# A change to a kernel

A Trainium2 kernel in raw Bass. Each change is traced through the code before it is run; then its result is given, and at the end why.

## The inputs

From the reference program:

~~~python
D_MODEL = 1024
BATCH = 1
SEQ = 512
DEPTH = 2
D_MIX = D_MODEL
D_CONV = D_MIX // 2
CONV_WIDTH = 31
CONV_PAD = CONV_WIDTH // 2
HEAD_DIM = 64
N_Q_HEADS = (D_MIX - D_CONV) // HEAD_DIM
N_KV_HEADS = 2
GQA_GROUP = N_Q_HEADS // N_KV_HEADS
D_ATTN = N_Q_HEADS * HEAD_DIM
D_KV = N_KV_HEADS * HEAD_DIM
D_IN = 2 * D_CONV + D_ATTN + 2 * D_KV
WINDOW = 128
BLOCK = 128
D_FF = 2816
EPS = 1e-6
kernel_name = "hybrid_conformer_conv_swa_alibi_macaron"
_drawn_inputs = setup_inputs
def setup_inputs(seed: int = 0) -> dict:
    key = jax.random.key(seed)
    ks = jax.random.split(key, 24)
    f32 = jnp.float32
    def nrm(k, shape, scale):
        return jax.random.normal(k, shape, f32) * scale
    def gain(k, shape):
        return 1.0 + 0.02 * jax.random.normal(k, shape, f32)
    return {
        "x": jax.random.normal(ks[0], (BATCH, SEQ, D_MODEL), f32),
        "ffn1_norm": gain(ks[1], (DEPTH, D_MODEL)),
        "ffn1_w_gate": nrm(ks[2], (DEPTH, D_MODEL, D_FF), D_MODEL ** -0.5),
        "ffn1_w_up": nrm(ks[3], (DEPTH, D_MODEL, D_FF), D_MODEL ** -0.5),
        "ffn1_w_down": nrm(ks[4], (DEPTH, D_FF, D_MODEL), D_FF ** -0.5),
        "mix_norm": gain(ks[5], (DEPTH, D_MODEL)),
        "w_in": nrm(ks[6], (DEPTH, D_MODEL, D_IN), D_MODEL ** -0.5),
        "conv_w": nrm(ks[7], (DEPTH, CONV_WIDTH, D_CONV), CONV_WIDTH ** -0.5),
        "conv_b": nrm(ks[8], (DEPTH, D_CONV), 0.01),
        "conv_ln_g": gain(ks[9], (DEPTH, D_CONV)),
        "conv_ln_b": nrm(ks[10], (DEPTH, D_CONV), 0.01),
        "attn_sink": nrm(ks[11], (DEPTH, N_Q_HEADS), 0.5),
        "out_norm_conv": gain(ks[12], (DEPTH, D_CONV)),
        "out_norm_attn": gain(ks[13], (DEPTH, D_ATTN)),
        "w_out": nrm(ks[14], (DEPTH, D_MIX, D_MODEL), D_MIX ** -0.5),
        "ffn2_norm": gain(ks[15], (DEPTH, D_MODEL)),
        "ffn2_w_gate": nrm(ks[16], (DEPTH, D_MODEL, D_FF), D_MODEL ** -0.5),
        "ffn2_w_up": nrm(ks[17], (DEPTH, D_MODEL, D_FF), D_MODEL ** -0.5),
        "ffn2_w_down": nrm(ks[18], (DEPTH, D_FF, D_MODEL), D_FF ** -0.5),
        "final_norm": gain(ks[19], (D_MODEL,)),
    }
def setup_inputs(seed=0):
    import zlib
    import numpy as np
    out = dict(_drawn_inputs(seed))
    spreads = {}
    factors = {'ffn1_norm': 4.496,
     'conv_b': 3.895,
     'conv_ln_g': 12.707,
     'conv_ln_b': 27.69,
     'out_norm_conv': 18.704,
     'out_norm_attn': 16.702,
     'ffn2_norm': 7.03,
     'final_norm': 8.002}
    for name, (base, spread) in spreads.items():
        noise = np.random.default_rng([zlib.crc32(name.encode()), seed]).standard_normal(out[name].shape)
        drawn = base * np.exp(spread * noise) if base else spread * noise
        out[name] = __import__('jax').numpy.asarray(drawn.astype(out[name].dtype))
    for name, factor in factors.items():
        out[name] = (out[name] * factor).astype(out[name].dtype)
    return out
~~~

## The kernel

This version passes the check below. Parts that the changes do not touch are left out, as marked.

~~~python
import math
from contextlib import ExitStack
import numpy as np
import concourse.bass as bass
from concourse import mybir
P = 128
D_MODEL, SEQ, DEPTH, D_FF = 1024, 512, 2, 2816
D_CONV, CONV_WIDTH, HEAD_DIM = 512, 31, 64
N_Q_HEADS, N_KV_HEADS = 8, 2
GROUP = N_Q_HEADS // N_KV_HEADS
CONV_PAD = CONV_WIDTH // 2
EPS = 1e-6
MASKED = 1e30
ND = D_MODEL // P
NF = D_FF // P
NC = D_CONV // P
NB = SEQ // P
RING = 4
LINE = 64
BANKS = 4
# ... lines 21 to 30 left out
FFN_SLOTS, MIX_SLOTS = 2 * NF + 4 * ND, 24
LAYER_SLOTS = 2 * FFN_SLOTS + MIX_SLOTS
FFN_TURNS, MIX_TURNS = 2 * NF, 24
LAYER_TURNS = 2 * FFN_TURNS + MIX_TURNS
OUT_A_TURN, OUT_C_TURN = 16, 24
SCALED = [t for t, name in enumerate(IN_TILES) if name[0] in "gkq"]
assert LAYER_SLOTS % RING == 0 and LAYER_TURNS % BANKS == 0
STATS = ["ffn1", "mix", "mean", "var", "attn", "conv", "ffn2"]
ROOTS = ["ffn1", "mix", "var", "attn", "conv", "ffn2"]
BY_TOKEN = ["var", "attn", "conv"]
G_MIX, G_FFN2, G_NEXT = 0, 8, 16
CONV_W = 24
# ... lines 43 to 58 left out
N_GROUPS = 2 * NB
N_UNITS = N_GROUPS * GROUP
UNITS = [(g, c) for g in range(N_GROUPS) for c in range(GROUP)]
# ... lines 62 to 69 left out
def attention_turns():
    turns = [("scores", *unit) for unit in UNITS[:LEAD]]
    for u, unit in enumerate(UNITS):
        turns.append(("turned", *unit))
        if u + LEAD < N_UNITS:
            turns.append(("scores", *UNITS[u + LEAD]))
        if u in SPREAD_AT:
            turns.append(("spread", SPREAD_AT.index(u), 0))
# ... lines 78 to 85 left out
V_TAPS = 21
P_TAPS = CONV_WIDTH - V_TAPS
V_ADDS = V_TAPS - 1
V_ORDER = ([(0, t) for t in range(1, 10)]
           + [tap for t in range(1, 12) for tap in ((1, t), (0, 9 + t))]
           + [(1, t) for t in range(12, 16)]
           + [tap for t in range(1, 6) for tap in ((2, t), (1, 15 + t))]
           + [(2, t) for t in range(6, 12)]
           + [tap for t in range(1, 10) for tap in ((3, t), (2, 11 + t))]
           + [(3, t) for t in range(10, 21)])
V_NO = {tap: n for n, tap in enumerate(V_ORDER)}
MERGE_BEFORE = {(1, 12): 0, (2, 9): 1}
FIRST_TAP_AT = {1: 0, 3: 1, 7: 2, 10: 3}
V_SPREAD = [0, 3, 5, 6, 6, 7, 5, 6, 5, 4, 4, 4, 2, 1]
P_SPREAD = [0, 1, 3, 3, 3, 4, 4, 4, 4, 4, 4, 3, 3, 0]
ADD_SPREAD = [0, 1, 3, 3, 3, 3, 3, 3, 3, 3, 3, 2, 2, 2]
LATE_ADDS = [3, 3]
PRODUCTS = 10
LATE_TAPS = [0, 1] * 6 + [1] * 8 + [6]
assert len(V_NO) == NC * V_ADDS and sum(V_SPREAD) + 2 + sum(LATE_TAPS) == NC * V_ADDS
assert sum(P_SPREAD) == sum(ADD_SPREAD) + sum(LATE_ADDS) == NC * P_TAPS
def encoder(nc, xT, first_gain, params, w_gu, w_down, w_in, w_out, out):
    with ExitStack() as ctx:
        def sb(name, shape, dt=F32, stack=ctx, align=32):
            return stack.enter_context(nc.sbuf_tensor(name, shape, dt, align_bytes=align))
        def sem(name):
            return ctx.enter_context(nc.semaphore(name))
        zero = sb("zero", [P, 1])
        std_token = sb("std_token", [P, NB])
        rstd_token = sb("rstd_token", [P, 2, NB])
        q_scale = sb("q_scale", [P, NC])
# ... lines 117 to 121 left out
        neg_max = sb("neg_max", [P, N_GROUPS, GROUP])
        p_sum = sb("p_sum", [P, N_GROUPS, GROUP])
        sink_arg = sb("sink_arg", [P, N_GROUPS, GROUP])
        sink_exp = sb("sink_exp", [P, N_GROUPS, GROUP])
        den = sb("den", [P, N_GROUPS, GROUP])
        r_den = sb("r_den", [P, N_GROUPS, GROUP])
        ones = sb("ones", [P, P])
        ones_r = sb("ones_r", [P, P], F32R)
        x = sb("x", [P, ND, SEQ], align=LINE)
        xs_hi = sb("xs_hi", [P, ND, SEQ], F32R)
        xs_lo = sb("xs_lo", [P, ND, SEQ], F32R)
        stage = sb("stage", [P, RING, 8 * P])
        w_hi = sb("w_hi", [P, RING, 8 * P], F32R)
        w_lo = sb("w_lo", [P, RING, 8 * P], F32R)
        work = sb("work", [P, BANKS, SEQ])
        sq = sb("sq", [P, SEQ])
        sq_sum = sb("sq_sum", [P, SEQ])
        with ExitStack() as region:
            sum_hi = sb("sum_hi", [P, SEQ], F32R, region)
            sum_lo = sb("sum_lo", [P, SEQ], F32R, region)
        pool_taps = sb("pool_taps", [P, SEQ])
        std = sb("std", [P, SEQ])
        rstd = sb("rstd", [P, SEQ])
        dist = sb("dist", [P, 3 * P])
        ident = sb("ident", [P, P])
        with ExitStack() as region:
            h_hi = sb("h_hi", [P, NF, SEQ], F32R, region)
            h_lo = sb("h_lo", [P, NF, SEQ], F32R, region)
        with ExitStack() as region:
            prob = sb("prob", [P, 2, GROUP, 3 * P], F32, region)
            pt = sb("pt", [P, PT_SLOTS, 3, GROUP, P], F32, region)
            y_conv = sb("y_conv", [P, NC, SEQ], F32, region)
            q_pair = sb("q_pair", [P, N_KV_HEADS, NC, SEQ], F32R, region)
            k_hi = sb("k_hi", [P, N_KV_HEADS, SEQ], F32R, region)
            k_lo = sb("k_lo", [P, N_KV_HEADS, SEQ], F32R, region)
            v = sb("v", [P, NB, P], F32, region)
            token_factors = sb("token_factors", [P, SEQ], F32, region)
            y_attn = sb("y_attn", [P, NC, SEQ], F32, region)
            glu = sb("glu", [P, NC, SEQ + 2 * CONV_PAD], F32, region)
# ... lines 161 to 163 left out
        channel_squares = [glu[:, c, CONV_PAD:CONV_PAD + SEQ] for c in range(NC)]
        squares = prob[:].rearrange("p a c n -> p (a c n)")[:, 0:NC * SEQ].rearrange("p (c n) -> p c n", c=NC)
# ... lines 166 to 172 left out
        with ExitStack() as region:
            result = sb("result", [P, ND, SEQ], F32, region)
            dist_int = sb("dist_int", [P, 3 * P], I32, region)
            dist_neg = sb("dist_neg", [P, 3 * P], F32, region)
        bank = [ctx.enter_context(nc.psum_tensor(f"bank{i}", [P, SEQ], F32)) for i in range(8)]
        side_bank = bank[7]
        conv_bank = [bank[2], bank[3]]
        landed = [sem(f"landed{i}") for i in range(RING)]
# ... lines 181 to 187 left out
        used = sem("used")
        half_used = sem("half_used")
# ... lines 190 to 238 left out
        pt_made = sem("pt_made")
# ... lines 240 to 245 left out
        y_split = sem("y_split")
# ... lines 247 to 261 left out
        def stat_no(l, name):
            return l * len(STATS) + STATS.index(name)
        def root_no(l, name):
            return l * len(ROOTS) + ROOTS.index(name)
        def sum_no(l, name):
            return l * 3 + ("ffn1", "mix", "ffn2").index(name)
        def spread_no(l, name):
            return l * len(BY_TOKEN) + BY_TOKEN.index(name)
        def scaled_no(l, t):
            return l * len(SCALED) + SCALED.index(t)
# ... lines 272 to 278 left out
        MIX_S, MIX_T = FFN_SLOTS, FFN_TURNS
        stat_bank = {"ffn1": side_bank, "mix": side_bank, "ffn2": side_bank, "attn": side_bank, "mean": bank[3], "var": bank[2], "conv": bank[3]}
        def square_bank(m):
            return bank[SQUARE_BANKS[(m - 1) % len(SQUARE_BANKS)]]
        def in_bank(t):
            return bank[IN_BANKS[t % BANKS]]
        def att_bank(turn, g, c):
            return bank[ATT_BANK[ATT[turn, g, c]]]
        def half(kv):
            return slice(HEAD_DIM * kv, HEAD_DIM * (kv + 1))
        V_SLOT = BANKS - 1
        block = ctx.enter_context(nc.Block())
        @block.sync
        def _(sp):
# ... lines 293 to 295 left out
            def ffn_loads(l, which, base):
                with sp.Fori(0, 2 * NF // RING) as i:
                    for j in range(RING):
                        src = w_gu[bass.ds(l, 1), which, bass.ds(i * RING + j, 1)]
# ... lines 300 to 303 left out
                with sp.Fori(0, ND) as m:
                    at = 0
# ... lines 306 to 329 left out
        def _(pool):
# ... lines 331 to 353 left out
            def ffn_steps(l, base, next_prep, last):
# ... lines 355 to 357 left out
                at = base + 2 * NF
# ... lines 359 to 370 left out
            pool.sem_inc(split, RING - 1)
# ... lines 372 to 374 left out
            for l in range(DEPTH):
# ... lines 376 to 391 left out
                def sink_args(b):
                    pool.wait_ge(scores_taken, l * N_UNITS + (b + 1) * 2 * GROUP)
# ... lines 394 to 396 left out
                def denominators(b):
                    pool.wait_ge(sink_exped, l * NB + b + 1)
                    pool.wait_ge(exped, l * N_UNITS + (b + 1) * 2 * GROUP)
# ... lines 400 to 434 left out
                for s in range(4):
                    low(l, MIX_S + 16 + s + RING, s % RING)
                    for m in (2 * s, 2 * s + 1):
                        pool.wait_ge(evicted, turn_no(l, MIX_T + OUT_A_TURN + m) + 1 + BANKS)
# ... lines 439 to 450 left out
        def _(act):
            def high(l, n, r, uses):
                act.wait_ge(landed[r], uses * 16 + 16)
                act.wait_ge(used, slot_no(l, n) + 1)
# ... lines 455 to 457 left out
            def root(l, name, by_token=False):
# ... lines 459 to 461 left out
                count = D_CONV if name in ("attn", "var", "conv") else D_MODEL
# ... lines 463 to 469 left out
            def ffn_steps(l, base, turns, name, last):
# ... lines 471 to 473 left out
                with act.Fori(0, NF // 2) as i:
                    for j in range(2):
                        f = i * 2 + j
                        high(l, base + f * 2 + RING, 2 * j, uses_of(l, base // RING + 1 + i, 0))
                        act.wait_ge(evicted, turn_no(l, turns + f * 2) + 1 + BANKS)
                        nc.scalar.activation(work[:, 2 * j, :], work[:, 2 * j, :], ACT.Silu).then_inc(silu_made, 1)
                        high(l, base + f * 2 + 1 + RING, 2 * j + 1, uses_of(l, base // RING + 1 + i, 0))
                at = base + 2 * NF
                def down(m, first, end):
                    for j in range(first, end):
                        high(l, at + m * 4 + RING + j, j, uses_of(l, at // RING + 1 + m, 0))
                with act.Fori(0, ND - 1) as m:
                    down(m, 0, RING)
                if not last:
                    down(ND - 1, 0, RING - 1)
                    square_last(prep_no(l, 1))
                    high_sum(l, "mix")
                    down(ND - 1, RING - 1, RING)
# ... lines 492 to 498 left out
            for m in range(ND):
                if m % 2 == 0:
                    act.wait_ge(x_landed[m // 2], 16)
                nc.scalar.activation(xs_hi[:, m, :], x[:, m, :], ACT.Copy,
# ... lines 503 to 518 left out
            for l in range(DEPTH):
                if l:
                    for j in range(RING - 1):
# ... lines 522 to 524 left out
                    high(l, RING - 1, RING - 1, uses_of(l, 0, 0))
                ffn_steps(l, 0, 0, "ffn1", last=False)
                def mix_high(s):
                    high(l, MIX_S + s + RING, s % RING, uses_of(l, (MIX_S + s) // RING + 1, 0))
                def tile_ready(t):
                    act.wait_ge(evicted, turn_no(l, MIX_T + t) + 1 + BANKS)
                def scaled_ready(t):
                    act.wait_ge(scaled, scaled_no(l, t) + 1)
                def gate_tanh(t):
                    scaled_ready(t)
                    nc.scalar.activation(in_bank(t)[:], in_bank(t)[:], ACT.Tanh, scale=0.5).then_inc(tanh_made, 1)
                def high_q(t, c):
                    scaled_ready(t)
                    for kv in range(N_KV_HEADS):
                        nc.scalar.activation(q_pair[half(kv), kv, c, :], in_bank(t)[half(kv), :],
                                             ACT.Copy).then_inc(qk_hi, 1)
                def double_high_k():
                    for kv in range(N_KV_HEADS):
                        act.wait_ge(qk_hi, l * N_KV_HEADS * (NC + 1) + kv + 1)
                        nc.scalar.activation(k_hi[half(1 - kv), kv, :], k_hi[half(kv), kv, :].bitcast(F32),
                                             ACT.Copy).then_inc(k_doubled, 1)
                def double_low_k(t):
                    act.wait_ge(k_low, l + 1)
                    tile_ready(t)
                    for kv in range(N_KV_HEADS):
                        nc.scalar.activation(k_lo[half(1 - kv), kv, :], k_lo[half(kv), kv, :].bitcast(F32),
                                             ACT.Copy).then_inc(k_doubled, 1)
                def high_k(t):
                    scaled_ready(t)
                    for kv in range(N_KV_HEADS):
                        nc.scalar.activation(k_hi[half(kv), kv, :], in_bank(t)[half(kv), :],
                                             ACT.Copy).then_inc(qk_hi, 1)
                def exp_scores(g, c):
# ... lines 558 to 560 left out
                    act.wait_ge(scores_taken, l * N_UNITS + g * GROUP + c + 1)
# ... lines 562 to 573 left out
                def products(first, count):
                    for n in range(first, first + count):
# ... lines 576 to 578 left out
                        at = CONV_W + c * CONV_WIDTH + V_TAPS + t
# ... lines 580 to 582 left out
                        nc.scalar.activation(to, glu[:, c, V_TAPS + t:V_TAPS + t + SEQ], ACT.Copy,
                                             scale=par[:, at:at + 1]).then_inc(tap_product, 1)
                def keep_turned(g, c):
                    n = keys_of(g // 2)[1]
                    act.wait_ge(turned, l * N_UNITS + g * GROUP + c + 1)
# ... lines 588 to 590 left out
                    nc.scalar.activation(pt[:, g % PT_SLOTS, 0:n, c, :], src, ACT.Copy).then_inc(pt_made, 1)
                def first_tap(c):
# ... lines 593 to 595 left out
                    at = CONV_W + c * CONV_WIDTH
                    nc.scalar.activation(conv_bank[c % 2][:], glu[:, c, 0:SEQ], ACT.Identity,
                                         bias=par[:, CONV_B + c:CONV_B + c + 1],
                                         scale=par[:, at:at + 1]).then_inc(first_tapped, 1)
                root(l, "mix")
                done = 0
                for t in range(12):
# ... lines 603 to 616 left out
                    elif name == "q0":
                        double_low_k(IN_TILES.index("k"))
# ... lines 619 to 634 left out
                def square_channels(c):
                    act.wait_ge(centred, l * NC + c + 1)
                    nc.scalar.activation(channel_squares[c], y_conv[:, c, :], ACT.Square).then_inc(y_squared, 1)
                def high_attention(c, half):
                    at = slice(half * SEQ // 2, (half + 1) * SEQ // 2)
                    nc.scalar.activation(xs_hi[:, c, at], y_attn[:, c, at], ACT.Copy,
                                         scale=par[:, G_ATTN + c:G_ATTN + c + 1]).then_inc(y_hi_made, 1)
                for u, (g, c) in enumerate(UNITS):
                    if g == PT_SLOTS - 1 and c == 0:
                        act.wait_ge(tap_added, (l + 1) * NC * (P_TAPS - 1))
                    keep_turned(g, c)
                    if u in KEEP_AT:
                        keep_factors(KEEP_AT.index(u))
                    late = u + LEAD - 1
                    if late < N_UNITS:
                        exp_scores(*UNITS[late])
                    if u in SINK_AT:
                        exp_sink(SINK_AT.index(u))
                    if 29 <= u < 32:
                        square_channels(u - 29)
                    if u == 25:
                        act.wait_ge(o_evicted, l * NB + NB // 2)
                    if 25 <= u < 29:
                        high_attention(u - 25, 0)
                    if c == 0 and g >= 4:
                        mix_high(12 + g - 4)
                square_channels(3)
                nc.scalar.activation(table_out[:], eps[:], ACT.Sqrt)
                act.wait_ge(o_evicted, l * NB + NB)
                for c in range(NC):
                    high_attention(c, 1)
                for c in range(NC):
                    nc.scalar.activation(squares[:, c, :], y_attn[:, c, :], ACT.Square).then_inc(y_squared, 1)
                root(l, "var", by_token=True)
                def activate_channels(c):
                    to = bank[LN_BANK[c]][:]
                    act.wait_ge(ln_scaled, l * NC + c + 1)
                    if LN_BANK.index(LN_BANK[c]) < c:
                        act.wait_ge(y_squared, (l * 3 + 2) * NC + LN_BANK.index(LN_BANK[c]) + 1)
# ... lines 674 to 679 left out
                def square_results(c):
                    own = bank[LN_BANK[c]][:]
                    act.wait_ge(y_split, l * 3 * NC + 2 * NC + c + 1)
                    nc.scalar.activation(own if c else channel_squares[0], own, ACT.Square).then_inc(y_squared, 1)
                root(l, "attn", by_token=True)
# ... lines 685 to 694 left out
                for m in range(ND):
                    act.wait_ge(x_made, l * ND + m + 1)
                    new_x = in_bank(m)[:]
                    nc.scalar.activation(x[:, m, :], new_x, ACT.Copy).then_inc(x_copied, 1)
                    nc.scalar.activation(xs_hi[:, m, :], new_x, ACT.Copy,
# ... lines 700 to 705 left out
                ffn_steps(l, FFN_SLOTS + MIX_SLOTS, FFN_TURNS + MIX_TURNS, "ffn2", last=True)
# ... lines 707 to 716 left out
            act.wait_ge(spread, spread_no(DEPTH, "var") + 2)
# ... lines 718 to 720 left out
        def _(dve):
# ... lines 722 to 738 left out
            def split_x(prep, m, gain, gain_at):
                dve.wait_ge(x_hi_made, prep * ND + m + 1)
                nc.vector.scalar_tensor_tensor(chunk(xs_lo, m), chunk(x, m), column(gain, gain_at + m),
                                               chunk(xs_hi, m).bitcast(F32), ALU.mult,
# ... lines 743 to 751 left out
            def token_recip(l, name):
                dve.wait_ge(std_made, root_no(l, name) + 1)
                nc.vector.reciprocal(rstd_token[:, int(name != "var"), :], std_token[:]).then_inc(rstd_made, 1)
# ... lines 755 to 758 left out
            def tile_summed(l, slot):
                dve.wait_ge(used, slot_no(l, slot) + 1 + RING)
# ... lines 761 to 764 left out
            def ffn_steps(l, base, turns, h_base, prep, name, gain_at, last=False):
# ... lines 766 to 786 left out
                for m in range(ND):
# ... lines 788 to 792 left out
                    if last and m == ND - 1:
                        dve.wait_ge(squared, prep * ND + ND)
                    nc.vector.tensor_copy(x[:, m, :], new_x).then_inc(x_kept, 1)
                    if last:
# ... lines 797 to 801 left out
                    nc.vector.tensor_scalar(xs_hi[:, m, :], new_x, par[:, gain_at + m:gain_at + m + 1], None,
# ... lines 803 to 812 left out
                    nc.vector.scalar_tensor_tensor(xs_lo[:, m, :], new_x, par[:, gain_at + m:gain_at + m + 1],
                                                   xs_hi[:, m, :].bitcast(F32), ALU.mult,
                                                   ALU.subtract).then_inc(x_split, 1)
            def high_x(m, gain, gain_at):
                nc.vector.tensor_scalar(chunk(xs_hi, m), chunk(x, m), column(gain, gain_at + m), None,
# ... lines 818 to 832 left out
            for l in range(DEPTH):
                ffn_steps(l, 0, 0, 0, prep_no(l, 1), "ffn1", G_MIX)
                def turn(t):
                    return MIX_T + t
                def in_summed(t):
                    tile_summed(l, MIX_S + (t if t < 12 else 13 + 2 * (t - 12)))
                def out_summed(slot, m):
                    if m % 2:
                        tile_summed(l, MIX_S + slot + m // 2)
                    else:
                        dve.wait_ge(half_used, l * ND + (slot - 16) + m // 2 + 1)
                def own_tile(t):
                    own(l, turn(t))
                def scale_in_place(t):
                    in_summed(t)
                    to = in_bank(t)[:]
# ... lines 849 to 854 left out
                def open_gate(t):
                    dve.wait_ge(tanh_made, l * NC + t // 2 + 1)
                    nc.vector.scalar_tensor_tensor(gate_scale[:], in_bank(t)[:], 1.0, rstd[:], ALU.add,
                                                   ALU.mult).then_inc(evicted, 1)
                def gated(t):
                    in_summed(t)
                    own_tile(t - 1)
                    nc.vector.scalar_tensor_tensor(glu[:, t // 2, CONV_PAD:CONV_PAD + SEQ], in_bank(t)[:], 0.5,
                                                   gate_scale[:], ALU.mult, ALU.mult).then_inc(evicted, 1)
                def low_k(t):
                    for kv in range(N_KV_HEADS):
                        dve.wait_ge(qk_hi, l * N_KV_HEADS * (NC + 1) + kv + 1)
                        nc.vector.tensor_tensor(k_lo[half(kv), kv, :], in_bank(t)[half(kv), :],
                                                k_hi[half(kv), kv, :].bitcast(F32),
                                                ALU.subtract).then_inc(*((evicted, 1) if kv else (k_low, 1)))
                def low_q(t, c):
                    for kv in range(N_KV_HEADS):
                        dve.wait_ge(qk_hi, l * N_KV_HEADS * (NC + 1) + N_KV_HEADS * (c + 1) + kv + 1)
                        low = nc.vector.tensor_tensor(q_pair[half(1 - kv), kv, c, :], in_bank(t)[half(kv), :],
                                                      q_pair[half(kv), kv, c, :].bitcast(F32), ALU.subtract)
                    low.then_inc(evicted, 1)
                def taps(first, count):
                    for n in range(first, first + count):
                        c, t = V_ORDER[n]
                        to = conv_bank[c % 2][:]
                        h = glu[:, c, t:t + SEQ]
# ... lines 881 to 893 left out
                def bias_scores(g, c, first_tap=0, n_taps=0):
                    b, kv = divmod(g, 2)
                    first, n = keys_of(b)
                    at = (first - (b - 1)) * P
                    dve.wait_ge(scored, l * N_UNITS + g * GROUP + c + 1)
                    if g >= PROBS:
                        dve.wait_ge(turned, l * N_UNITS + (g - PROBS) * GROUP + c + 1)
                    dve.wait_ge(consts_p, 5)
                    if n_taps:
                        taps(first_tap, n_taps)
                    else:
                        dve.sem_inc(scores_seen, 1)
                    nc.vector.tensor_tensor_reduce(
                        out=probs[g % PROBS][:, c, 0:n * P], in0=att_bank("scores", g, c)[:, 0:n * P],
                        in1=dist[:, at:at + n * P], scale=slope(kv, c),
                        scalar=neg_sink[:, kv * GROUP + c:kv * GROUP + c + 1], op0=ALU.add, op1=ALU.min,
                        accum_out=neg_max[:, g, c:c + 1]).then_inc(scores_taken, 1)
# ... lines 911 to 925 left out
                nc.vector.memset(glu[:, :, CONV_PAD + SEQ:], 0.0).then_inc(padded, 1)
# ... lines 927 to 933 left out
                for t in range(13):
                    name = IN_TILES[t]
                    if name[0] == "a":
                        gated(t)
                        taps(done, V_SPREAD[t])
                    else:
                        scale_in_place(t)
                        taps(done, min(2, V_SPREAD[t]))
                        if name[0] == "g":
                            open_gate(t)
                        elif name == "k":
                            low_k(t)
                        else:
                            low_q(t, int(name[1]))
                        taps(done + min(2, V_SPREAD[t]), max(0, V_SPREAD[t] - 2))
                    done += V_SPREAD[t]
                for c in range(3):
                    bias_scores(0, c)
                taps(done, V_SPREAD[13])
                done += V_SPREAD[13]
                bias_scores(0, 3)
                bias_scores(1, 0)
                bias_scores(1, 1)
                in_summed(13)
                nc.vector.tensor_tensor(work[:, V_SLOT, :], in_bank(13)[:], rstd[:], ALU.mult).then_inc(evicted, 3)
                bias_scores(1, 2)
                bias_scores(1, 3)
                bias_scores(2, 0)
                for c in range(1, GROUP):
                    bias_scores(2, c)
# ... lines 964 to 971 left out
                def split_attention(c, half):
                    at = slice(half * SEQ // 2, (half + 1) * SEQ // 2)
                    dve.wait_ge(y_hi_made, l * 3 * NC + half * NC + c + 1)
                    nc.vector.scalar_tensor_tensor(xs_lo[:, c, at], y_attn[:, c, at],
                                                   par[:, G_ATTN + c:G_ATTN + c + 1],
                                                   xs_hi[:, c, at].bitcast(F32), ALU.mult,
                                                   ALU.subtract).then_inc(y_split, 1)
# ... lines 979 to 981 left out
                for u, (g, c) in enumerate(UNITS):
                    if u + LEAD < N_UNITS:
                        late = LATE_TAPS[u] if u < len(LATE_TAPS) else 0
                        bias_scores(*UNITS[u + LEAD], done, late)
# ... lines 986 to 988 left out
                    elif u < len(LATE_TAPS):
                        taps(done, LATE_TAPS[u])
                        done += LATE_TAPS[u]
                    if u in RECIP_AT:
                        reciprocals(RECIP_AT.index(u))
                    if u in EVICT_AT:
                        normalise(EVICT_AT.index(u))
                    if u == len(LATE_TAPS):
                        merge(3)
                        dve.wait_ge(taps_merged, l * NC + NC)
                        dve.wait_ge(channels_added, l * (NC - 1) + NC - 2)
                        nc.vector.tensor_tensor(channel_sum[:], channel_sum[:], y_conv[:, NC - 1, :],
                                                ALU.add).then_inc(channels_added, 1)
                    if u == 28:
                        dve.wait_ge(stat_made, stat_no(l, "mean") + 1)
                    if 28 <= u < 32:
                        centre(u - 28)
                    if u == 31:
                        for i in range(NC):
                            split_attention(i, 0)
                assert done == NC * V_ADDS, done
                def out_a(m):
                    if m >= BANKS:
                        dve.wait_ge(x_half, l * ND + m - BANKS + 1)
                    out_summed(16, m)
                    nc.vector.tensor_tensor(work[:, m % BANKS, :], in_bank(m)[:], rstd[:],
                                            ALU.mult).then_inc(evicted, 1)
                def scale_channels(c):
                    dve.wait_ge(y_squared, l * 3 * NC + c + 1)
                    nc.vector.tensor_tensor(y_conv[:, c, :], y_conv[:, c, :], stat_bank["var"][:],
                                            ALU.mult).then_inc(ln_scaled, 1)
                def add_result_squares(n):
# ... lines 1021 to 1029 left out
                for c in range(NC):
                    split_attention(c, 1)
# ... lines 1032 to 1034 left out
                token_recip(l, "var")
                dve.wait_ge(spread, spread_no(l, "var") + 1)
                for c in range(NC):
                    scale_channels(c)
                token_recip(l, "attn")
                take_rstd(2 * l, spread_no(l, "attn") + 1, "attn")
                def split_channels(c):
                    dve.wait_ge(y_hi_made, l * 3 * NC + 2 * NC + c + 1)
                    nc.vector.scalar_tensor_tensor(y_lo[:, c, :], bank[LN_BANK[c]][:],
                                                   par[:, G_CONV + c:G_CONV + c + 1],
                                                   y_hi[:, c, :].bitcast(F32), ALU.mult,
                                                   ALU.subtract).then_inc(y_split, 1)
# ... lines 1047 to 1056 left out
                own(l, turn(OUT_A_TURN + ND - 1))
                token_recip(l, "conv")
                take_rstd(2 * l + 1, spread_no(l, "conv") + 1, "conv")
                def split_new_x(m):
                    dve.wait_ge(x_hi_made, prep_no(l, 2) * ND + m + 1)
                    nc.vector.scalar_tensor_tensor(xs_lo[:, m, :], in_bank(m)[:], par[:, G_FFN2 + m:G_FFN2 + m + 1],
                                                   xs_hi[:, m, :].bitcast(F32), ALU.mult,
                                                   ALU.subtract).then_inc(x_split, 1)
                for m in range(ND):
                    out_summed(20, m)
                    nc.vector.tensor_tensor(in_bank(m)[:], in_bank(m)[:], rstd[:], ALU.mult).then_inc(out_scaled, 1)
                    dve.wait_ge(x_half, l * ND + m + 1)
                    dve.wait_ge(out_scaled, l * ND + m + 1)
                    nc.vector.tensor_tensor(in_bank(m)[:], in_bank(m)[:], x[:, m, :], ALU.add).then_inc(x_made, 1)
# ... lines 1071 to 1073 left out
                ffn_steps(l, FFN_SLOTS + MIX_SLOTS, FFN_TURNS + MIX_TURNS, NF, prep_no(l, 3), "ffn2", G_NEXT,
                          last=l == DEPTH - 1)
            token_recip(DEPTH, "ffn1")
            dve.wait_ge(x_kept, DEPTH * 2 * ND)
            dve.wait_ge(spread, spread_no(DEPTH, "var") + 1)
# ... lines 1079 to 1082 left out
        def _(pe):
            pe.sem_inc(used, RING)
            def triple(to, wh, wl, mh, ml, first, last):
                nc.tensor.matmul(to, wh, mh, start=first, stop=False)
                nc.tensor.matmul(to, wh, ml, start=False, stop=False)
                return nc.tensor.matmul(to, wl, mh, start=False, stop=last)
            def weights(r, i):
                at = slice(i * P, (i + 1) * P)
                return w_hi[:, r, at], w_lo[:, r, at]
            def take(l, n):
                pe.wait_ge(split, slot_no(l, n) + 1 + RING)
            def open_bank(l, turn):
                pe.wait_ge(evicted, turn_no(l, turn) + 1)
# ... lines 1096 to 1102 left out
            def sum_tokens(to, of):
                for b in range(NB):
                    last = nc.tensor.matmul(to[:, b:b + 1], of[:, b * P:(b + 1) * P], ones[:, 0:1],
                                            start=True, stop=True)
                last.then_inc(stat_made, 1)
            def spread_factors(l, name, to=None):
                pe.wait_ge(rstd_made, root_no(l, name) + 2)
                to, factors = to or stat_bank[name], rstd_token[:, int(name != "var"), :]
                for b in range(NB):
                    last = nc.tensor.matmul(to[:, b * P:(b + 1) * P], factors[:, b:b + 1].to_broadcast([P, P]),
                                            ident[:], start=True, stop=True)
                last.then_inc(spread, 1)
            def model_tile(l, n, r, turn, b, prep=None, part=(0, ND), between=None):
                first, end = part
                take(l, n)
                if first == 0:
                    open_bank(l, turn)
                    if prep is not None:
                        pe.wait_ge(x_split, prep * ND + BANKS + 1)
                for k in range(first, end):
                    if prep is not None:
                        pe.wait_ge(x_split, prep * ND + k + 1)
                    last = triple(bank[b][:], *weights(r, k - first), xs_hi[:, k, :], xs_lo[:, k, :], k == 0,
                                  k == ND - 1)
                    if k == end - 1:
                        last.then_inc(used, 1)
                    if between and k in between:
                        between[k]()
# ... lines 1131 to 1133 left out
            def add_spare(count):
                for n in range(count):
                    nc.tensor.matmul(bank[4][:], w_hi[:, 0, 0:P], xs_hi[:, 0, :], start=True, stop=True)
            def first_tiles(turn):
                def high_high(j, k):
                    if j == 0:
                        pe.wait_ge(x_hi_made, k + 1)
                    nc.tensor.matmul(bank[j][:], weights(j, k)[0], xs_hi[:, k, :], start=k == 0, stop=False)
                def high_low(j, k):
                    if j == 0:
                        pe.wait_ge(x_split, k + 1)
                    nc.tensor.matmul(bank[j][:], weights(j, k)[0], xs_lo[:, k, :], start=False, stop=False)
                def low_high(j, k):
                    last = nc.tensor.matmul(bank[j][:], weights(j, k)[1], xs_hi[:, k, :], start=False, stop=k == ND - 1)
                    if k == ND - 1:
                        last.then_inc(used, 1)
                open_bank(0, turn)
# ... lines 1151 to 1164 left out
                open_bank(0, turn + 1)
# ... lines 1166 to 1169 left out
                take(0, 1)
                for k in range(ND):
                    low_high(1, k)
            def ffn_steps(l, base, turns, h_base, prep, name, next_prep):
# ... lines 1174 to 1176 left out
                for j in range(2 * int(first), 4):
                    model_tile(l, base + j, j, turns + j, j, prep if j == 0 else None,
                               between={4: lambda: x_statistic(l, name)} if j == 2 else None)
# ... lines 1180 to 1182 left out
                for m in range(ND):
                    if m < BANKS:
                        open_bank(l, turns + 2 * NF + m)
# ... lines 1186 to 1189 left out
                    for n, count in enumerate(DOWN):
                        take(l, base + 2 * NF + m * 4 + n)
                        pe.wait_ge(h_split, l * 2 * NF + h_base + f + count)
                        for k in range(count):
                            last = triple(bank[m % BANKS][:], *weights(n, k), h_hi[:, f, :], h_lo[:, f, :], f == 0,
                                          f == NF - 1)
                            f += 1
                        last.then_inc(used, 1)
            pe.wait_ge(consts_v, 1)
            pe.wait_ge(consts_p, 3)
            for l in range(DEPTH):
                ffn_steps(l, 0, 0, 0, prep_no(l, 0), "ffn1", prep_no(l, 1))
                def in_tile(t, between=None):
                    model_tile(l, MIX_S + t, t % RING, MIX_T + t, IN_BANKS[t % BANKS], prep_no(l, 1) if t == 0 else None,
                               between=between)
                def half_tile(t, half):
                    s = 12 + 2 * (t - 12) + half
                    model_tile(l, MIX_S + s, s % RING, MIX_T + t, IN_BANKS[t % BANKS], part=(4 * half, 4 * half + 4))
                def tile_taken(t):
                    pe.wait_ge(evicted, turn_no(l, MIX_T + t) + 1 + BANKS)
                def bank_taken(k):
                    if ATT_BEFORE[k] is None:
                        tile_taken({6: 9, 4: 10, 5: 11, 0: 12, 1: 13}[ATT_BANK[k]])
                    elif ATT_BEFORE[k][0] == "scores":
                        pe.wait_ge(scores_taken, l * N_UNITS + UNITS.index(ATT_BEFORE[k][1:]) + 1)
                    elif ATT_BEFORE[k][0] == "spread":
                        pe.wait_ge(factors_kept, l * NB + ATT_BEFORE[k][1] + 1)
                    else:
                        pe.wait_ge(pt_made, l * N_UNITS + UNITS.index(ATT_BEFORE[k][1:]) + 1)
                def scores(g, c):
# ... lines 1220 to 1222 left out
                    q, keys = slice(b * P, (b + 1) * P), slice(first * P, (first + n) * P)
                    to = att_bank("scores", g, c)[:, 0:n * P]
                    tile_taken(IN_TILES.index(f"q{c}"))
# ... lines 1226 to 1229 left out
                def turn_weights(g, c):
                    n = keys_of(g // 2)[1]
                    k = ATT["turned", g, c]
                    pe.wait_ge(exped, l * N_UNITS + g * GROUP + c + 1)
                    bank_taken(k)
                    for i in range(n):
                        last = nc.tensor.transpose(att_bank("turned", g, c)[:, i * P:(i + 1) * P],
                                                   probs[g % PROBS][:, c, i * P:(i + 1) * P], ident[:])
                    last.then_inc(turned, 1)
                def weigh_values(b, i):
                    first, n = keys_of(b)
                    pe.wait_ge(pt_made, l * N_UNITS + (b + 1) * 2 * GROUP)
                    if b:
                        pe.wait_ge(o_evicted, l * NB + b)
                    for kv in range(N_KV_HEADS):
                        rows = slice(HEAD_DIM * kv, HEAD_DIM * (kv + 1))
                        last = nc.tensor.matmul(side_bank[rows, :], v[:, first + i, rows],
                                                pt[:, (2 * b + kv) % PT_SLOTS, i, :, :].rearrange("p c q -> p (c q)"),
                                                start=i == 0, stop=i == n - 1, tile_position=(0, HEAD_DIM * kv))
                    if i == n - 1:
                        last.then_inc(o_made, 1)
                def spread_denominators(b):
                    pe.wait_ge(r_den_made, l * NB + b + 1)
                    bank_taken(ATT["spread", b, 0])
                    for c in range(GROUP):
                        for kv in range(N_KV_HEADS):
                            rows = slice(HEAD_DIM * kv, HEAD_DIM * (kv + 1))
                            last = nc.tensor.matmul(att_bank("spread", b, 0)[rows, c * P:(c + 1) * P],
                                                    r_den[:, 2 * b + kv, c:c + 1].to_broadcast([P, HEAD_DIM]),
                                                    ident[:], start=True, stop=True, tile_position=(0, HEAD_DIM * kv))
                    last.then_inc(factors_spread, 1)
                def out_tile(first_slot, m, hi, lo, done, between):
                    s = first_slot + m // 2
                    for c in range(NC):
                        if m == 0:
                            pe.wait_ge(y_split, l * 3 * NC + done + c + 1)
                        last = triple(in_bank(m)[:], *weights(s % RING, 4 * (m % 2) + c),
                                      hi[:, c, :], lo[:, c, :], c == 0, c == NC - 1)
                        if c == NC - 1:
                            last.then_inc(used if m % 2 else half_used, 1)
                        if (m, c) in between:
                            between[m, c]()
                def attention_tiles(between):
                    take(l, MIX_S + 16)
                    for half in range(2):
                        at = slice(half * SEQ // 2, (half + 1) * SEQ // 2)
                        for m in range(2):
                            if half == 0:
                                open_bank(l, MIX_T + OUT_A_TURN + m)
                            for c in range(NC):
                                if m == 0:
                                    pe.wait_ge(y_split, l * 3 * NC + half * NC + c + 1)
                                last = triple(in_bank(m)[:, at], *weights(16 % RING, 4 * m + c),
                                              xs_hi[:, c, at], xs_lo[:, c, at], c == 0, c == NC - 1)
                            if half:
                                last.then_inc(used if m else half_used, 1)
                    channel_variance()
                    for m in range(2, ND):
                        if m % 2 == 0:
                            take(l, MIX_S + 16 + m // 2)
                        open_bank(l, MIX_T + OUT_A_TURN + m)
                        out_tile(16, m, xs_hi, xs_lo, 0, between)
                def channel_tiles(between):
                    for m in range(ND):
                        if m % 2 == 0:
                            take(l, MIX_S + 20 + m // 2)
                        if m >= BANKS:
                            pe.wait_ge(x_split, prep_no(l, 2) * ND + m - BANKS + 1)
                        else:
                            open_bank(l, MIX_T + OUT_C_TURN + m)
                        out_tile(20, m, y_hi, y_lo, 2 * NC, between)
                def channel_mean():
                    pe.wait_ge(channels_added, (l + 1) * (NC - 1))
                    statistic("mean", channel_sum[:])
                def channel_variance():
                    pe.wait_ge(squares_added, (l + 1) * (NC - 1))
                    sum_tokens(stat_bank["var"], channel_squares[0])
                def attention_statistic():
                    pe.wait_ge(result_added, (l * 2 + 1) * (NC - 1))
                    sum_tokens(stat_bank["attn"], squares[:, 0, :])
# ... lines 1310 to 1331 left out
                for b in range(NB):
                    last = nc.tensor.transpose(side_bank[:, b * P:(b + 1) * P], work[:, V_SLOT, b * P:(b + 1) * P],
                                               ident[:])
                last.then_inc(v_turned, 1)
                for c in range(1, GROUP):
                    scores(2, c)
                for u, (g, c) in enumerate(UNITS):
                    turn_weights(g, c)
                    if u + LEAD < N_UNITS:
                        scores(*UNITS[u + LEAD])
                    if u == 0:
                        pe.wait_ge(v_made, l + 1)
                    if u in WEIGH_AT:
                        weigh_values(*WEIGH_AT[u])
                    if u in SPREAD_AT:
                        spread_denominators(SPREAD_AT.index(u))
                    if u == 28:
                        channel_mean()
                for i in range(keys_of(NB - 1)[1]):
                    weigh_values(NB - 1, i)
                attention_tiles({(2, 1): lambda: spread_factors(l, "var"),
                                 (2, 2): attention_statistic, (3, 0): lambda: spread_factors(l, "attn")})
                channel_tiles({(0, 1): conv_statistic, (1, 2): lambda: spread_factors(l, "conv")})
                pe.wait_ge(x_split, prep_no(l, 2) * ND + ND - 2)
                ffn_steps(l, FFN_SLOTS + MIX_SLOTS, FFN_TURNS + MIX_TURNS, NF, prep_no(l, 2), "ffn2", prep_no(l, 3))
            for of in (sq_sum, sq):
                if of is sq_sum:
                    pe.wait_ge(sq_added, (DEPTH * 3 + 1) * ND - 1)
                else:
                    add_spare(SPARE_SQUARE)
                    pe.wait_ge(squared, (DEPTH * 3 + 1) * ND)
                for b in range(NB):
                    last = nc.tensor.matmul(side_bank[:, b:b + 1], of[:, b * P:(b + 1) * P], ones[:, 0:1],
                                            start=of is sq_sum and b == 0, stop=of is sq and b == NB - 1)
            last.then_inc(stat_made, 1)
            add_spare(SPARE_ROOT)
            spread_factors(DEPTH, "ffn1")
            spread_factors(DEPTH, "ffn1", bank[0])
# ... lines 1370 to 1381 left out
def kernel(**inputs):
    import concourse.bacc as bacc
    from concourse.bass_utils import run_bass_kernel_spmd
    a = {k: np.asarray(v) for k, v in inputs.items()}
# ... lines 1386 to 1407 left out
    arrays = {
        "xT": a["x"].reshape(SEQ, D_MODEL).T,
# ... lines 1410 to 1416 left out
    arrays = {k: np.ascontiguousarray(v) for k, v in arrays.items()}
    nc = bacc.Bacc("TRN2", target_bir_lowering=False, num_devices=1)
    args = [nc.dram_tensor(k, v.shape, mybir.dt.from_np(v.dtype), kind="ExternalInput").ap()
            for k, v in arrays.items()]
    out = nc.dram_tensor("out", (D_MODEL, SEQ), F32, kind="ExternalOutput").ap()
    encoder(nc, *args, out)
    r = run_bass_kernel_spmd(nc, [arrays], core_ids=[0])
    return np.ascontiguousarray(r.results[0]["out"].T).reshape(1, SEQ, D_MODEL)
~~~

## The check

Each version is built for the chip and then run in the instruction-level simulator with its race detector on. The run must end, and the outputs must be finite and agree with the reference within bounds. A version can fail by a data race, a semaphore race, a deadlock, NaN or inf, wrong values, a read of memory that it has not written, or a refusal by the build. The simulator fills memory that was never written with NaN and refuses most reads of bytes that still belong to an earlier tile.

## Change 1, to the kernel above

~~~diff
--- before.py
+++ after.py
@@ -650,15 +650,14 @@
                         exp_scores(*UNITS[late])
                     if u in SINK_AT:
                         exp_sink(SINK_AT.index(u))
-                    if 29 <= u < 32:
-                        square_channels(u - 29)
                     if u == 25:
                         act.wait_ge(o_evicted, l * NB + NB // 2)
                     if 25 <= u < 29:
                         high_attention(u - 25, 0)
                     if c == 0 and g >= 4:
                         mix_high(12 + g - 4)
-                square_channels(3)
+                for c in range(NC):
+                    square_channels(c)
                 nc.scalar.activation(table_out[:], eps[:], ACT.Sqrt)
                 act.wait_ge(o_evicted, l * NB + NB)
                 for c in range(NC):
@@ -1000,12 +999,11 @@
                         nc.vector.tensor_tensor(channel_sum[:], channel_sum[:], y_conv[:, NC - 1, :],
                                                 ALU.add).then_inc(channels_added, 1)
                     if u == 28:
+                        for i in range(NC):
+                            split_attention(i, 0)
                         dve.wait_ge(stat_made, stat_no(l, "mean") + 1)
                     if 28 <= u < 32:
                         centre(u - 28)
-                    if u == 31:
-                        for i in range(NC):
-                            split_attention(i, 0)
                 assert done == NC * V_ADDS, done
                 def out_a(m):
                     if m >= BANKS:
@@ -1269,26 +1267,39 @@
                             last.then_inc(used if m % 2 else half_used, 1)
                         if (m, c) in between:
                             between[m, c]()
+                def attention_half(m, half, between=None):
+                    at = slice(half * SEQ // 2, (half + 1) * SEQ // 2)
+                    slot = 16 + m // 2
+                    if half == 0:
+                        open_bank(l, MIX_T + OUT_A_TURN + m)
+                    for c in range(NC):
+                        if m == 0:
+                            pe.wait_ge(y_split, l * 3 * NC + half * NC + c + 1)
+                        last = triple(in_bank(m)[:, at], *weights(slot % RING, 4 * (m % 2) + c),
+                                      xs_hi[:, c, at], xs_lo[:, c, at], c == 0, c == NC - 1)
+                        if half and c == NC - 1:
+                            last.then_inc(used if m % 2 else half_used, 1)
+                        if between and c in between:
+                            between[c]()
+                def first_halves():
+                    take(l, MIX_S + 16)
+                    pe.wait_ge(pt_made, l * N_UNITS + UNITS.index((N_GROUPS - 1, 0)) + 1)
+                    for m in range(2):
+                        attention_half(m, 0)
                 def attention_tiles(between):
-                    take(l, MIX_S + 16)
-                    for half in range(2):
-                        at = slice(half * SEQ // 2, (half + 1) * SEQ // 2)
-                        for m in range(2):
-                            if half == 0:
-                                open_bank(l, MIX_T + OUT_A_TURN + m)
-                            for c in range(NC):
-                                if m == 0:
-                                    pe.wait_ge(y_split, l * 3 * NC + half * NC + c + 1)
-                                last = triple(in_bank(m)[:, at], *weights(16 % RING, 4 * m + c),
-                                              xs_hi[:, c, at], xs_lo[:, c, at], c == 0, c == NC - 1)
-                            if half:
-                                last.then_inc(used if m else half_used, 1)
+                    take(l, MIX_S + 17)
+                    for m in range(2, 4):
+                        attention_half(m, 0)
+                    for m in range(2):
+                        attention_half(m, 1)
                     channel_variance()
-                    for m in range(2, ND):
+                    for m in range(2, 4):
+                        attention_half(m, 1, between.get(m))
+                    for m in range(4, ND):
                         if m % 2 == 0:
                             take(l, MIX_S + 16 + m // 2)
                         open_bank(l, MIX_T + OUT_A_TURN + m)
-                        out_tile(16, m, xs_hi, xs_lo, 0, between)
+                        out_tile(16, m, xs_hi, xs_lo, 0, {(m, c): act for c, act in between.get(m, {}).items()})
                 def channel_tiles(between):
                     for m in range(ND):
                         if m % 2 == 0:
@@ -1343,14 +1354,16 @@
                         pe.wait_ge(v_made, l + 1)
                     if u in WEIGH_AT:
                         weigh_values(*WEIGH_AT[u])
+                    if u == N_UNITS - 1:
+                        first_halves()
                     if u in SPREAD_AT:
                         spread_denominators(SPREAD_AT.index(u))
                     if u == 28:
                         channel_mean()
                 for i in range(keys_of(NB - 1)[1]):
                     weigh_values(NB - 1, i)
-                attention_tiles({(2, 1): lambda: spread_factors(l, "var"),
-                                 (2, 2): attention_statistic, (3, 0): lambda: spread_factors(l, "attn")})
+                attention_tiles({2: {3: lambda: spread_factors(l, "var")}, 3: {1: attention_statistic},
+                                 4: {0: lambda: spread_factors(l, "attn")}})
                 channel_tiles({(0, 1): conv_statistic, (1, 2): lambda: spread_factors(l, "conv")})
                 pe.wait_ge(x_split, prep_no(l, 2) * ND + ND - 2)
                 ffn_steps(l, FFN_SLOTS + MIX_SLOTS, FFN_TURNS + MIX_TURNS, NF, prep_no(l, 2), "ffn2", prep_no(l, 3))
~~~

### Trace

1. The diff, hunk by hunk.
 - ScalarE (`act`): `square_channels(0..2)` leaves u = 29..31. All four calls now follow the unit loop. Touches `y_conv`, `channel_squares` (in `glu`), `centred`, `y_squared`.
 - VectorE: `split_attention(i, 0)` moves from u == 31 to u == 28, ahead of the `stat_made` wait. Touches `xs_lo` columns 0:256, `y_hi_made`, `y_split`.
 - TensorE: new `attention_half` and `first_halves`. `attention_tiles` runs m = 0..3 in halves. Touches `in_bank(0..3)`, weight slots 16 and 17, `used`, `half_used`, `evicted`, `y_split`, `pt_made`.
 - TensorE loop: `first_halves()` at u == 31, before the possible `spread_denominators`.
 - The `between` map: "var" spread at (2, 3), attention statistic at (3, 1), "attn" spread at (4, 0). Before they were (2, 1), (2, 2), (3, 0).

2. ScalarE move. `square_channels(c)` waits `centred >= l*NC + c + 1`, supplied by VectorE's `centre(u - 28)` for u = 28..31. Those wait for `stat_made` of "mean", supplied by `channel_mean()` on TensorE at u == 28. ScalarE reaches the squares after `keep_turned` of unit 31, which needs `turned` from `turn_weights` at u == 31, issued before `first_halves`. The squares take no data from `first_halves`. The `y_squared` order stays channels 0..3, then the attention squares. Closed by the unchanged increment order.

3. VectorE move. `split_attention(c, 0)` waits `y_hi_made >= l*12 + c + 1`, which ScalarE gives at u = 25..28 through `high_attention(u - 25, 0)`. Its own wait is `o_evicted >= l*4 + 2`. Could ScalarE at u = 28 be waiting for something behind VectorE's u = 28? `keep_turned(7, 0)` needs `turned` 29, from TensorE's u = 28 iteration. The warm-up issues scores for units 0..11, so LEAD is 12, and exponentials finish at ScalarE u = 20. `mix_high(15)` at u = 28 needs `used` of slot 15, a half tile. No later VectorE instruction appears in that chain. The mean at TensorE u = 28 waits for `channels_added`, produced at VectorE u = 21. The printed waits close it.

4. Weight slots. `take(l, MIX_S + 16)` needs slot 16's low part. Its high part comes from `mix_high(12)` at ScalarE u = 16, and slot 17's from `mix_high(13)` at u = 20. The Pool calls that make those low parts are left out. On completion, m = 0 gives `half_used`, m = 1 gives `used`, m = 2 `half_used`, m = 3 `used`, one each and only with `half` = 1. `out_summed(16, m)` asks for `half_used >= l*8 + m//2 + 1` for even m and slot 16 + m//2 for odd m. The counts agree.

5. Banks of the first halves. From `tile_taken({6: 9, 4: 10, 5: 11, 0: 12, 1: 13})` and `IN_BANKS[t % BANKS]`, tiles 12, 13, 10, 11 give IN_BANKS = [0, 1, 4, 5]. So `first_halves` writes banks 0 and 1, which also serve attention turns. It waits `pt_made >= l*32 + 29`, so turned units through 28 have been copied. Is the last attention reader of bank 1 unit 28 or later? The assignment `ATT_BANK` and `SPREAD_AT` are left out, so this stays open and supports no finding.

6. Accumulation in the split banks. Bank 0 gets columns 0:256 with start at c = 0 and stop at c = 3, then columns 256:512 later with another start. The Trainium skill's PSUM page says `first_mm` clears bits over the whole 2 KiB bank and not data. The first half's group is closed by then, so its data stays. Banks 4 and 5 (m = 2, 3) follow the same form, after `weigh_values(3, ...)` has waited for all 32 `pt_made`. Closed for these halves.

7. The `between` map. How far does TensorE get before the "attn" spread?
 - m = 2, half 1: `between.get(2)` = {3: var}. `spread_factors(l, "var")` waits `rstd_made >= root_no + 2`, which depends on `channel_variance()`, issued earlier. Available.
 - m = 3, half 1: after c = 1, `attention_statistic()`. Its squares come from ScalarE and the summing engine, with no dependence on later TensorE work visible.
 - m = 4: the loop runs `take(l, MIX_S + 18)`, then `open_bank(l, MIX_T + OUT_A_TURN + 4)`, then `out_tile(16, 4, ...)`. Only inside `out_tile`, at (4, 0), does `spread_factors(l, "attn")` run.

8. What does that `open_bank` require? It waits `evicted >= turn_no(l, MIX_T + 20) + 1`. `tile_taken(t)` waits `turn_no + 1 + BANKS` for turn t to be evicted, so `evicted` carries an offset of 4, and the wait for turn 20 asks for turn 16 to be evicted. Count in the mix: tiles 0..12 give one each (13), tile 13 gives 3 (turns 13, 14, 15), total 16. Turn 16 is therefore the first `out_a(m)`, m = 0. The wait needs 17 mix evictions.

9. What does `out_a(0)` require? It computes `in_bank(0) * rstd` into `work` and then increments `evicted`. The `rstd` it needs is the attention norm's, loaded by `take_rstd(2 * l, spread_no(l, "attn") + 1, "attn")`. That step takes the `spread` count that only `spread_factors(l, "attn")` on TensorE raises. The calls of `out_a` fall in omitted lines. Could one stand before `take_rstd`? Then it would multiply by an earlier norm's `rstd`, since no other attention factors are loaded, and the passing version would give wrong values. So turn 16 cannot be evicted before the "attn" spread.

10. Cycle in layer 0: TensorE stands at `open_bank` for turn 20, waiting for eviction 17. VectorE stands at `take_rstd` for "attn", waiting for `spread`. The increment of `spread` is behind TensorE's wait in its own queue. Does any other increment satisfy either wait? `evicted` increments come from VectorE's turns in order, and `spread` in this stretch comes from TensorE alone. Before the change the spread stood at (3, 0), where `open_bank` for turn 19 needed only turn 15, already counted by the `then_inc(evicted, 3)`. Neither wait can end.

11. Remaining place: `channel_tiles` and its `between` keys keep their tuple form, and `out_tile` receives `{(m, c): act}` for m = 4..7, so key types match. The comprehension's `act` is local and shadows nothing used there.

12. Ranking. The cycle of step 10 holds on every schedule and is reached in the first layer. The bank 1 question of step 5 comes earlier in time but rests on an unseen assignment, so it is only possible. The forecast is that TensorE and VectorE wait on each other for ever.

Verdict before the run: it deadlocks (chance of passing: 3 in 100).

### Result

The version deadlocked.

~~~text
DeadlockException: Deadlock detected!
simulate(): machine quiescent with 54 timeline(s) still parked — deadlock:
  core 0 I-10094: parked on SemWait { wait: SyncWait { sync_type: semaphore, id: 113, ant_name: Some("split"), wait_mode: sem_ge_reg, wait_value: None, wait_reg: Some("SP_tmp_422") }, receive_overhead_ns: 0 }
  core 0 I-1850: parked on SemWait { wait: SyncWait { sync_type: semaphore, id: 172, ant_name: Some("y_split"), wait_mode: sem_ge_imm, wait_value: Some(9), wait_reg: None }, receive_overhead_ns: 8 }
  core 0 I-3399: parked on SemWait { wait: SyncWait { sync_type: semaphore, id: 130, ant_name: Some("spread"), wait_mode: sem_ge_imm, wait_value: Some(2), wait_reg: None }, receive_overhead_ns: 7 }
  core 0 I-6245: parked on SemWait { wait: SyncWait { sync_type: semaphore, id: 116, ant_name: Some("evicted"), wait_mode: sem_ge_imm, wait_value: Some(65), wait_reg: None }, receive_overhead_ns: 29 }
[cut]
~~~

## Trying a fix

Step 10: TensorE's `evicted` 65 is 44 + 20 + 1 for turn 20, and VectorE's `spread` 2 is layer 0's "attn" factors. The moved key `4: {0: ...}` must supply that spread before turn 20's `open_bank`; tile 3's end follows `attention_statistic` and precedes it.

~~~diff
--- before.py
+++ after.py
@@ -1363,6 +1363,6 @@
                 for i in range(keys_of(NB - 1)[1]):
                     weigh_values(NB - 1, i)
-                attention_tiles({2: {3: lambda: spread_factors(l, "var")}, 3: {1: attention_statistic},
-                                 4: {0: lambda: spread_factors(l, "attn")}})
+                attention_tiles({2: {3: lambda: spread_factors(l, "var")},
+                                 3: {1: attention_statistic, 3: lambda: spread_factors(l, "attn")}})
                 channel_tiles({(0, 1): conv_statistic, (1, 2): lambda: spread_factors(l, "conv")})
                 pe.wait_ge(x_split, prep_no(l, 2) * ND + ND - 2)
~~~

The spread now precedes `open_bank` for turn 20. It needs only the statistic issued after c = 1 of the same tile, so `take_rstd` ends and `out_a(0)` supplies the seventeenth eviction. The counts of `spread`, `used` and `half_used` stay the same. The remaining risk is a second fault hidden by the deadlock, chiefly the reuse of banks 0 and 1 by `first_halves`, whose assignment is left out; the first run reported no race there. Chance of passing: 84 in 100.

The patched version passed the check.

The pass confirms that the "attn" spread before turn 20's `open_bank` ends the cycle in both layers, and no race is reported in banks 0 and 1; no chip ran it. The fault is cured and the split halves stay. Given up is a spread inside tile 4, after its first triple. The forecast's "It needs only the statistic" is too narrow: `rstd_made` for "attn" also stands behind VectorE's wait for the "var" spread, issued at m = 2.

## Why change 1 failed

The rule is code arithmetic: a semaphore's increment may not stand, in its engine's queue, behind a wait that depends on it. Before the change the key (3, 0) kept this rule, because turn 19 asks for the eviction of turn 15 and no `out_a`.

A chip would hang too: the Trainium skill's page on debugging hangs names unsatisfiable semaphore waits as a cause, and its tensor engine page keeps matmuls in program order.

The trace in hindsight. Steps 8 to 10 decided it, and they hold. Step 9 placed `out_a` after `take_rstd` by argument, since the calls are left out; the parked wait for the spread supports it. Step 3 said "The printed waits close it", yet `o_evicted` likely comes from `normalise` at `EVICT_AT`, and both are left out; the patched version's pass settles this for both layers. Step 5 inferred `IN_BANKS` from a map whose entry for bank 6 does not fit that formula, and left bank 1 open. The patched version keeps `first_halves` and its `pt_made` wait and passes with the race detector on, so the run shows no fault there, though the assignment itself stays unseen.

To carry over. When a callback that raises a semaphore is moved to a later output tile, compute the bank wait in front of its new place and check that the eviction it asks for does not itself depend on that semaphore.
